# A change to a kernel

A Trainium2 kernel in raw Bass. Each change is traced through the code before it is run; then its result is given, and at the end why.

## The inputs

From the reference program:

~~~python
D_MODEL = 1024
BATCH = 1
SEQ = 256
DEPTH = 2
N_A = DEPTH // 2
N_B = DEPTH - N_A
D_FF = 2816
D_RNN = 1280
N_GATE_BLOCKS = 5
GATE_BW = D_RNN // N_GATE_BLOCKS
CONV_WIDTH = 4
LRU_C = 8.0
N_HEADS = 16
HEAD_DIM = D_MODEL // N_HEADS
DILATION_PAIRS = ((128, 1), (512, 4), (2048, 16))
N_GROUPS = len(DILATION_PAIRS)
DEEPNORM_ALPHA = float((2 * DEPTH) ** 0.25)
DEEPNORM_BETA = float((8 * DEPTH) ** -0.25)
LN_EPS = 1e-5
NEG_INF = -1e30
N_META = 16
CHUNK = 128
PAD = (-N_META) % CHUNK
RET_HEADS = 4
RET_DK = 48
RET_DV = 96
RET_QK = RET_HEADS * RET_DK
RET_W = RET_HEADS * RET_DV
POOL_WINDOWS = (2, 4, 8, 16)
POOL_GROUP = 64
POOL_W = len(POOL_WINDOWS) * POOL_GROUP
FOX_HEADS = 6
FOX_DH = 64
FOX_W = FOX_HEADS * FOX_DH
D_MIX = RET_W + POOL_W + FOX_W
IN_SPLITS = (RET_QK, RET_QK, RET_W, RET_W, POOL_W, FOX_W, FOX_W, FOX_W, FOX_HEADS)
D_IN = sum(IN_SPLITS)
D_FF_2 = -(-8 * D_MODEL // (3 * 256)) * 256
ROPE_BASE = 10000.0
NEG_INF_2 = -1e30
def setup_inputs(seed=0):
    out = dict(first_inputs(seed))
    for name, value in second_inputs(seed + 1).items():
        if name != "x":
            out[name + "_2"] = value
    return out
def setup_inputs(seed=0):
    import zlib
    import numpy as np
    out = dict(_drawn_inputs(seed))
    spreads = {}
    factors = {'rg_conv_b': 5.294,
     'rg_gate_b': 8.0,
     'ln_emb_g_2': 5.212,
     'ln_emb_b_2': 5.05,
     'ret_gn_g_2': 8.0,
     'ln1_g_2': 3.87,
     'ln1_b_2': 3.765,
     'ln2_g_2': 4.111,
     'ln2_b_2': 3.903}
    for name, (base, spread) in spreads.items():
        noise = np.random.default_rng([zlib.crc32(name.encode()), seed]).standard_normal(out[name].shape)
        drawn = base * np.exp(spread * noise) if base else spread * noise
        out[name] = __import__('jax').numpy.asarray(drawn.astype(out[name].dtype))
    for name, factor in factors.items():
        out[name] = (out[name] * factor).astype(out[name].dtype)
    return out
~~~

## The kernel

This version passes the check below. Parts that the changes do not touch are left out, as marked.

~~~python
import numpy as np
import concourse.bass as bass
from concourse import mybir
P = 128
D = 1024
KD = D // P
SEQ = 256
META = 16
TOK = SEQ + META
FF = 2816
KF = FF // P
HALF_F = KF // 2
RNN = 1280
KR = RNN // P
# ... lines 15 to 17 left out
U_BEHIND = {("u", 2): (0,), ("u", 3): (1,), ("u", 4): (2,), ("u", 5): (3,), ("u", 6): (4, 5), ("u", 7): (6,), ("u", 8): (7,),
            ("u", 9): (8,), ("gate", 3): (9,)}
RG_VECTOR = [("y", m) for m in range(1, 6)]
H_PARTS = ((0, 5), (5, 8), (8, 10))
CONV = 4
HEADS = 16
GROUPS = 3
PAIRS = HEADS // 2
HD = 64
DILATIONS = ((128, 1), (512, 4), (2048, 16))
SCORES = P + SEQ
RET_HEADS, RET_DK, RET_DV = 4, 48, 96
HALF_DK = RET_DK // 2
POOL_WINDOWS = (2, 4, 8, 16)
POOL_PAD = max(POOL_WINDOWS)
FOX_HEADS, FOX_W = 6, 384
LOGIT_ROW = RET_DV
# ... lines 35 to 40 stand in the diff
CHUNK = HALF_F * P
QT = (112, 96, 64)
QT_AT = (0, 112, 208)
KEY_COLS = tuple(TOK - a for a in QT_AT)
KEY_AT = (0, TOK, TOK + KEY_COLS[1])
KEYS_ALL = sum(KEY_COLS)
FOX_COLS = tuple(a + n for a, n in zip(QT_AT, QT))
FOX_AT = (0, FOX_COLS[0], FOX_COLS[0] + FOX_COLS[1])
FOX_SCORES = sum(FOX_COLS)
MIX_K = RET_HEADS + 2 + 3
WIN_TILES = 22
ROT0, VR0, GATE0, POOL0, FOX0 = 0, 4, 7, 11, 13
N_LN = 11
C_G, C_B = 0, N_LN * KD
C_CW = 2 * N_LN * KD
C_CB = C_CW + CONV * KR
C_GB = C_CB + KR
# ... lines 58 to 94 left out
def build(nc, x_in, meta_in, par_in, con_in, bias_in, con2_in, poolw_in, weights, out):
    fp32, fp32r = mybir.dt.float32, mybir.dt.float32r
    ALU, ACT = mybir.AluOpType, mybir.ActivationFunctionType
    AX = mybir.AxisListType
    stages = plan()
    by_name = {st.name: st for st in stages}
    first = -(-nc.sbuf_base // 32) * 32
    slab_bytes = nc.sbuf_usable_end - first - 64
    slab = nc.sbuf_tensor("slab", [P, slab_bytes // 4], fp32)
    slab.__enter__()
    cursor = [first]
    def place(name, free, dtype=fp32):
        t = nc.alloc_sbuf_tensor_at(name, [P, *free], dtype, offset=cursor[0])
        cursor[0] += -(-4 * int(np.prod(free)) // 32) * 32
        assert cursor[0] <= first + slab_bytes, name
        return t
    raw = [place(f"raw{i}", [CHUNK]) for i in range(SLOTS)]
    whi = [place(f"whi{i}", [CHUNK], fp32r) for i in range(SLOTS)]
    wlo = [place(f"wlo{i}", [CHUNK], fp32r) for i in range(SLOTS)]
    x_hi = place("x_hi", [KD, TOK], fp32r)
    x_lo = place("x_lo", [KD, TOK], fp32r)
    ax = place("ax", [KD, TOK])
    r_at = cursor[0]
    r = place("r", [KD, TOK])
    sq_at = cursor[0]
    sq = place("sq", [KD, TOK])
    hhi_at = cursor[0]
    h_hi = place("h_hi", [KF, TOK], fp32r)
    hlo_at = cursor[0]
    h_lo = place("h_lo", [KF, TOK], fp32r)
    con = place("con", [3 * P])
    ident, ones_d, ones_head = con[:, 0:P], con[:, P:2 * P], con[:, 2 * P:3 * P]
    par = place("par", [N_PAR])
# ... lines 128 to 137 stand in the diff
    prod = place("prod", [2, TOK])
    spc = place("spc", [KR])
    nspc = place("nspc", [KR])
    lser = place("lser", [5, KR])
    mix_at = cursor[0]
    uc = place("uc", [KR, SEQ])
    dec = place("dec", [KR, SEQ])
    tnh = place("tnh", [KR, SEQ])
    ybr = place("ybr", [KR, SEQ])
    cursor[0] = mix_at
    kT = place("kT", [KD, SEQ])
    v_tok = place("v_tok", [2, D])
    qT = place("qT", [2, GROUPS, SEQ])
    dist = place("dist", [GROUPS, SCORES])
    s_at = place("s_at", [2, GROUPS, SCORES])
    nmax = place("nmax", [2, 2])
# ... lines 154 to 191 left out
    psum = nc.psum_tensor("psum", [P, 8, 512], fp32)
    ps = psum.__enter__()
    sems = []
    def sem(name):
        s = nc.semaphore(name)
        sems.append(s)
        return s.__enter__()
# ... lines 199 to 204 left out
    raw_landed = [sem(f"raw_landed{i}") for i in range(SLOTS)]
    w_hi_done = sem("w_hi_done")
    w_lo_done = sem("w_lo_done")
    chunk_used = sem("chunk_used")
    acc_free = sem("acc_free")
    x_hi_done = sem("x_hi_done")
    x_ready = sem("x_ready")
    ax_done = sem("ax_done")
    gate_done = sem("gate_done")
    h_hi_done = sem("h_hi_done")
    h_ready = sem("h_ready")
    mean_done = sem("mean_done")
    shift_done = sem("shift_done")
    shifted = sem("shifted")
    ax_shifted = sem("ax_shifted")
    xc_done = sem("xc_done")
# ... lines 221 to 232 stand in the diff
    dve_step = sem("dve_step")
    act_step = sem("act_step")
    ser_e = sem("ser_e")
    spc_done = sem("spc_done")
    u_raw = sem("u_raw")
    pad_zero = sem("pad_zero")
    conv_done = sem("conv_done")
    u_hi_done = sem("u_hi_done")
    u_ready = sem("u_ready")
    tanh_done = sem("tanh_done")
    iu_done = sem("iu_done")
    dec_done = sem("dec_done")
    a2_done = sem("a2_done")
    v_arg = sem("v_arg")
    v_root = sem("v_root")
    gelu_done = sem("gelu_done")
# ... lines 249 to 310 left out
        return *at(st, i, j + AHEAD), cols
    norms = [("out0", SEQ, "x"), ("rg_out", SEQ, "x"), ("out1", SEQ, "x"), ("out2", SEQ, "x"),
             ("o", SEQ, "x"), ("out3", SEQ, "y"), ("emb", TOK, "x"), ("mixo0", TOK, "x"),
             ("out4", TOK, "x"), ("mixo1", SEQ, "x"), ("out5", SEQ, "y")]
    norm_no = {name: n for n, (name, _, _) in enumerate(norms)}
    version, versions = {"start": 0}, 1
    for name, _, kind in norms:
        if kind == "x":
            version[name] = versions
            versions += 1
    tok0 = lambda T: TOK - T
    x_of = {}
    now = "start"
    for st in stages:
        x_of[st.name] = version[now]
        if st.name in norm_no:
# ... lines 327 to 333 stand in the diff
    acc = lambda bank, T: ps[:, bank, 0:T]
    h_base = [KF * f for f in range(6)]
    @block.sync
    def _(sp):
        def load(st, i, j, first=False):
            n, slot, _ = at(st, i, j)
            if not first:
                sp.wait_ge(w_lo_done, n - SLOTS + 1)
            sp.dma_start(raw[slot][:, 0:st.cols], weights[st.name][SLOTS * i + j]).then_inc(raw_landed[slot], 16)
        for st in stages:
            start = 0
            if st.n0 == 0:
                for j in range(SLOTS):
                    load(st, 0, j, first=True)
                    if j < 2:
                        half = slice(KD // 2 * j, KD // 2 * (j + 1))
# ... lines 350 to 380 left out
    def _(pe):
        def products(slot, tile, hi, lo, bank, T, start, stop, rows=P):
            w = slice(tile * P, (tile + 1) * P)
            nc.tensor.matmul(acc(bank, T), whi[slot][0:rows, w], hi, start=start, stop=False)
            nc.tensor.matmul(acc(bank, T), whi[slot][0:rows, w], lo, start=False, stop=False)
            return nc.tensor.matmul(acc(bank, T), wlo[slot][0:rows, w], hi, start=False, stop=stop)
        def x_tile(k, T):
            return x_hi[:, k, tok0(T):TOK], x_lo[:, k, tok0(T):TOK]
        def from_x(st, i, j, bank, behind, arriving=False):
            T = tokens[st.name]
# ... lines 391 to 393 left out
            for k in range(KD):
                if arriving:
                    pe.wait_ge(x_ready, k + 1)
                last = products(slot, k, *x_tile(k, T), bank, T, k == 0, k == KD - 1)
            last.then_inc(chunk_used, 1)
        def first_chunks(st):
            T = tokens[st.name]
# ... lines 401 to 417 left out
        def from_h(st, i, j, tiles, ready=None, begun=None):
            first = isinstance(i, int) and i == 0
            todo = [k for k in range(tiles) if not (begun and first and j < 2 and k in begun)]
# ... lines 421 to 423 left out
            for n, k in enumerate(todo):
                if ready and j == 0 and first:
# ... lines 426 to 429 left out
        def h_products(st, i, j, k, start, stop):
            T = tokens[st.name]
# ... lines 432 to 439 left out
        def keep_warm(count):
            for _ in range(count):
                nc.tensor.matmul(acc(7, SEQ), h_hi[:, 0, 0:P], h_hi[:, 0, 0:SEQ], start=True, stop=True)
        def shift(st, i, j):
            if isinstance(i, int) and i == 0 and j == (2 if st.chunks == 2 * KD else 1):
                T = tokens[st.name]
                pe.wait_ge(inputs_in, 32)
                pe.wait_ge(acc_free, st.u0 + 1)
                nc.tensor.matmul(acc(7, T), ones_d, r[:, 0, tok0(T):TOK], start=True, stop=True).then_inc(shift_done, 1)
        def ffn(f):
            st = by_name[f"in{f}"]
            all_from_x(st, lambda i, j: 2 * i + (st.u0 + j // 2 - 1))
            so = by_name[f"out{f}"]
            T = tokens[so.name]
            def half(i, j):
                n, slot, _ = at(so, i, j)
                if j % 2 == 0:
                    pe.wait_ge(acc_free, 2 * i + (so.u0 + j // 2 - 1))
                pe.wait_ge(w_lo_done, n + 1)
                for t in range(HALF_F):
                    k = (j % 2) * HALF_F + t
                    if t == 0 or k >= KF - 2:
                        pe.wait_ge(h_ready, h_base[f] + (HALF_F if k == 0 else KF - 2 if t == 0 else k + 1))
                    last = products(slot, t, h_hi[:, k, 0:T], h_lo[:, k, 0:T], j // 2, T, k == 0, k == KF - 1)
                last.then_inc(chunk_used, 1)
                shift(so, i, j)
            steps(pe, so.chunks, half, start=1)
        def layer_norm(name):
# ... lines 468 to 509 stand in the diff
            first_chunks(st)
            dense = [s for s, (kind, _) in enumerate(RG_ORDER) if kind != "gate"]
            for s in range(FIRST, st.chunks):
                kind, b = RG_ORDER[s]
                i, j = s // SLOTS, s % SLOTS
                if kind != "gate":
                    c = dense.index(s)
                    from_x(st, i, j, c % 4, st.u0 + (dense[c - 4] + 1 if c >= 4 else 0))
                    continue
                n, slot, _ = at(st, i, j)
                pe.wait_ge(w_lo_done, n + 1)
                if b:
                    pe.wait_ge(acc_free, st.u0 + RG_ORDER.index(("gate", b - 1)) + 1)
                pe.wait_ge(u_ready, 2 * b + 2)
                for m in range(4):
                    for k in range(2):
# ... lines 526 to 533 left out
            def ready(k):
                for n, (first, _) in enumerate(H_PARTS):
                    if k == first:
                        pe.wait_ge(rg_ready, n + 1)
            steps(pe, so.chunks, lambda i, j: from_h(so, i, j, KR, ready=ready, begun=early))
        def keys_values():
# ... lines 540 to 542 left out
            for t in range(2):
                for m in range(KD):
                    last = nc.tensor.transpose(ps[:, 4 + 2 * t + m // 4, (m % 4) * P:(m % 4 + 1) * P],
                                               sq[:, m, t * P:(t + 1) * P], ident)
            last.then_inc(vT_done, 1)
        def attention():
# ... lines 549 to 556 left out
            def scores(a):
# ... lines 558 to 561 left out
                for g in range(GROUPS):
                    nc.tensor.matmul(ps[:, 2 + g, 0:P], qT[rows, hp % 2, g, 0:P], kT[rows, hp, 0:P], start=True, stop=True)
                    last = nc.tensor.matmul(ps[:, 2 + g, P:SCORES], qT[rows, hp % 2, g, P:SEQ], kT[rows, hp, :],
                                            start=True, stop=True)
                last.then_inc(scored, 1)
            def transposed(a):
# ... lines 568 to 570 left out
                for n in range(SCORES // P):
                    last = nc.tensor.transpose(ps[:, 5, n * P:(n + 1) * P], s_at[:, a % 2, 0, n * P:(n + 1) * P], ident)
                last.then_inc(pT_done, 1)
            def values(a):
                hp, e = a // 2, a % 2
                o = ps[HD * e:HD * (e + 1), 6 + hp % 2, :]
# ... lines 577 to 579 left out
                col = slice(HD * a, HD * (a + 1))
                nc.tensor.matmul(o[:, 0:SEQ], v_tok[:, 0, col], pT[:, a % 2, 0:SEQ], start=True, stop=False)
                nc.tensor.matmul(o[:, P:SEQ], v_tok[:, 1, col], pT[:, a % 2, SEQ:SEQ + P],
# ... lines 583 to 615 left out
        def hybrid(l):
# ... lines 617 to 628 left out
            def fox_scores(h):
# ... lines 630 to 639 left out
                for q, (bank, c) in enumerate(((b, 0), (b, FOX_AT[1]), (b + 1, 0))):
                    n = FOX_COLS[q]
                    o = ps[0:QT[q], bank, c:c + n]
# ... lines 643 to 646 left out
            def fox_transposed(h):
# ... lines 648 to 650 left out
                for k in range(3):
                    for q in range(k, 3):
                        to, c = KEY_AT[k] + QT_AT[q] - QT_AT[k], FOX_AT[q] + QT_AT[k]
                        last = nc.tensor.transpose(ps[0:QT[k], 4, to:to + QT[q]], s_fox[0:QT[q], b, c:c + QT[k]],
                                                   con[0:QT[q], 0:QT[q]])
                last.then_inc(pT_done, 1)
            def by_values(o, v, col, weights_t):
                for k in range(3):
                    last = nc.tensor.matmul(o[:, QT_AT[k]:TOK], v[0:QT[k], k, col],
                                            weights_t[0:QT[k], KEY_AT[k]:KEY_AT[k] + KEY_COLS[k]], start=k == 0, stop=k == 2)
                return last
            def fox_values(h):
                o = ps[HD * (h % 2):HD * (h % 2 + 1), 5, :]
# ... lines 664 to 666 left out
            def transposes(src, tiles, dst_bank):
                for t in range(3):
                    for m in range(tiles):
                        last = nc.tensor.transpose(ps[0:QT[t], dst_bank[t][0], dst_bank[t][1] + m * P:dst_bank[t][1] + (m + 1) * P],
                                                   src[:, m, token_tiles(t)], ident)
# ... lines 672 to 674 left out
            def ret_scores(h):
# ... lines 676 to 681 left out
                for k in range(3):
                    o = ps[0:QT[k], 2 + h % 2, KEY_AT[k]:KEY_AT[k] + KEY_COLS[k]]
# ... lines 684 to 687 left out
            def ret_values(h):
# ... lines 689 to 692 left out
                o = ps[0:RET_DV, out_bank[h], :]
                by_values(o, vr_tok, slice(RET_DV * h, RET_DV * (h + 1)), s_fox[:, h % 2, 0:KEYS_ALL]).then_inc(ret_o, 1)
            def ret_means(h):
                pe.wait_ge(ret_osb, RET_HEADS * l + h + 1)
                nc.tensor.matmul(ps[0:RET_DV, out_bank[h], 0:TOK], ones_head[0:RET_DV, 0:RET_DV], osb[0:RET_DV, h, :],
                                 start=True, stop=True).then_inc(ret_mean, 1)
            def ret_variance(h):
                pe.wait_ge(ret_sq, RET_HEADS * l + h + 1)
                heads = con2[0:RET_DV, B_HEAD + RET_HEADS * h:B_HEAD + RET_HEADS * (h + 1)]
                nc.tensor.matmul(ps[0:RET_HEADS, 2, 0:TOK], heads, sqh[0:RET_DV, h % 2, :],
                                 start=h == 0, stop=h == RET_HEADS - 1).then_inc(ret_var, 1)
            def ret_spread(h):
                pe.wait_ge(ret_rstd, l + 1)
                nc.tensor.matmul(ps[0:RET_DV, out_bank[h], 0:TOK], con2[0:RET_HEADS, B_EXP + h * P:B_EXP + h * P + RET_DV],
                                 std4[0:RET_HEADS, :], start=True, stop=True).then_inc(ret_bc, 1)
            def pool_products():
                pe.wait_ge(pool_done, l + 1)
                pe.wait_ge(ret_std, l + 1)
                for m in range(2):
                    last = nc.tensor.matmul(acc(2 + m, TOK), poolw[:, l, m, :], w_b[:, m, POOL_PAD:], start=True, stop=True)
# ... lines 713 to 760 left out
        for _ in range(8):
            nc.tensor.matmul(acc(7, SEQ), sums[:, 0, 0:P], sums[:, 0, 0:SEQ], start=True, stop=True)
# ... lines 763 to 775 left out
        layer_norm("emb")
# ... lines 777 to 782 left out
    def _(act):
        own = [0]
        def link(ins):
            own[0] += 1
            ins.then_inc(act_step, 1)
# ... lines 788 to 797 left out
        def round_ahead(st, i, j, count=1):
            if st.name in behind_norm and isinstance(i, int) and i == 0:
# ... lines 800 to 802 left out
                for k in range((0, 0, 2, 5)[j], (0, 2, 5, KD)[j]):
                    nc.scalar.activation(ax[:, k, t], r[:, k, t], ACT.Identity, scale=ALPHA,
                                         bias=ab[:, KD * n + k:KD * n + k + 1]).then_inc(ax_done, 1)
# ... lines 806 to 808 left out
        def before_norm(st):
            nc.scalar.activation(spare[:, :], eps[:, :], ACT.Sqrt)
# ... lines 811 to 826 left out
        def ffn(f):
            st = by_name[f"in{f}"]
            T = tokens[st.name]
            def step(i, j):
# ... lines 831 to 833 left out
                if j % 2 == 0:
# ... lines 835 to 837 left out
                    nc.scalar.activation(sgate[:, j // 2, 0:T], acc(j, T), ACT.Silu).then_inc(gate_done, 1)
# ... lines 839 to 847 left out
        def square(st, i, j):
            T = tokens[st.name]
            t = slice(tok0(T), TOK)
            if isinstance(i, int) and i + j == 0:
                return
            if isinstance(i, int) and i + j == 1:
                act.wait_ge(shifted, norm_stages.index(st.name) + 1)
                nc.scalar.activation(sq[:, 0, t], r[:, 0, t], ACT.Square).then_inc(sq_done, 1)
            act.wait_ge(acc_free, i + (st.u0 + j + 1))
            nc.scalar.activation(sq[:, i + j, t], r[:, i + j, t], ACT.Square).then_inc(sq_done, 1)
        def squares(st):
            def step(i, j):
                m = SLOTS * i + j
                round_ahead(st, i, j)
                if m == st.chunks - 1:
                    before_norm(st)
                if m:
                    square(st, 0, m - 1)
            steps(act, st.chunks, step)
            square(st, 0, st.chunks - 1)
        def layer_norm(name):
# ... lines 869 to 887 stand in the diff
            b = lambda k: par[:, C_B + KD * n + k:C_B + KD * n + k + 1]
            for k in range(KD):
                act.wait_ge(xn_done, KD * n + k + 1)
                if kind == "x":
                    nc.scalar.activation(x_hi[:, k, t], r[:, k, t], ACT.Identity, bias=b(k)).then_inc(x_hi_done, 1)
                else:
                    nc.scalar.activation(r[:, k, t], r[:, k, t], ACT.Identity, bias=b(k)).then_inc(y_done, 1)
            last_norm[:] = n, t
        def recurrent():
            st = by_name["rg"]
            col = lambda c, k: par[:, c + k:c + k + 1]
            def round_u(m):
                act.wait_ge(conv_done, m + 1)
                nc.scalar.activation(h_hi[:, KR + m, 0:SEQ], uc[:, m, :], ACT.Copy).then_inc(u_hi_done, 1)
            def tanh(m):
                nc.scalar.activation(tnh[:, m, :], dec[:, m, :], ACT.Tanh, scale=spc[:, m:m + 1]).then_inc(tanh_done, 1)
# ... lines 904 to 906 left out
            def decay_squared(half):
# ... lines 908 to 910 left out
                nc.scalar.activation(a2[:, :, :], dec[:, 5 * half:5 * half + 5, :], ACT.Square).then_inc(a2_done, 1)
            def root(half):
                c = slice(5 * half, 5 * half + 5)
                act.wait_ge(v_arg, half + 1)
                nc.scalar.activation(tnh[:, c, :], tnh[:, c, :], ACT.Sqrt).then_inc(v_root, 1)
            def gelu(part):
                first, end = H_PARTS[part]
                act.wait_ge(acc_free, st.u0 + RG_ORDER.index(("y", end - 1)) + 1)
                nc.scalar.activation(ybr[:, first:end, :], ybr[:, first:end, :], ACT.Gelu_apprx_tanh).then_inc(gelu_done, 1)
            def round_result(part):
                first, end = H_PARTS[part]
                act.wait_ge(rg_prod, part + 1)
                nc.scalar.activation(h_hi[:, first:end, 0:SEQ], dec[:, first:end, :], ACT.Copy).then_inc(rg_hi, 1)
            act.wait_ge(pad_zero, 1)
            for s, (kind, m) in enumerate(RG_ORDER):
# ... lines 926 to 949 left out
                if kind == "u":
                    bank = acc((m % 4), SEQ)
                    if m >= 2:
                        act.wait_ge(conv_done, m - 1)
                    nc.scalar.activation(upad[:, m % 2, CONV - 1:], bank, ACT.Copy).then_inc(u_raw, 1)
                    nc.scalar.activation(uc[:, m, :], bank, ACT.Identity, scale=col(C_CW, (CONV - 1) * KR + m),
                                         bias=col(C_CB, m)).then_inc(acc_free, 1)
                elif kind == "gate":
                    for d in range(2):
                        nc.scalar.activation(dec[:, 2 * m + d, :], acc(4 + d, SEQ), ACT.Sigmoid, bias=col(C_GB, 2 * m + d))
                    for d in range(2):
                        last = nc.scalar.activation(ybr[:, 2 * m + d, :], acc(6 + d, SEQ), ACT.Sigmoid,
                                                    bias=col(C_GB, KR + 2 * m + d))
                    last.then_inc(acc_free, 1)
                else:
                    act.wait_ge(iu_done, m // 2 + 1)
                    nc.scalar.activation(ybr[:, m, :], acc((KR + m) % 4, SEQ), ACT.Copy).then_inc(acc_free, 1)
# ... lines 967 to 970 left out
        def keys_values():
            st = by_name["kv"]
            for s in range(2 * KD):
                round_ahead(st, s // SLOTS, s % SLOTS)
                act.wait_ge(chunk_used, st.n0 + s + 1)
                dst = kT[:, s, :] if s < KD else sq[:, s - KD, 0:SEQ]
                nc.scalar.activation(dst, acc(s % SLOTS, SEQ), ACT.Copy).then_inc(acc_free, 1)
            act.wait_ge(vT_done, 1)
            for t in range(2):
                for half in range(2):
                    nc.scalar.activation(v_tok[:, t, 512 * half:512 * half + 512], ps[:, 4 + 2 * t + half, :],
                                         ACT.Copy).then_inc(v_copied, 1)
        def attention():
            st = by_name["q"]
            def query(s):
# ... lines 986 to 990 left out
                nc.scalar.activation(qT[:, hp % 2, s % GROUPS, :], acc(two_banks(s), SEQ), ACT.Copy,
                                     scale=float(HD) ** -0.5).then_inc(acc_free, 1)
            def exps(a):
                act.wait_ge(nmax_done, a + 1)
                b = a % 2
                nc.scalar.activation(s_at[:, b, :, 0:P], s_at[:, b, :, 0:P], ACT.Exp,
                                     bias=nmax[:, b, 0:1], accum_out=den[:, b, 0:1])
                nc.scalar.activation(s_at[:, b, :, P:], s_at[:, b, :, P:], ACT.Exp,
                                     bias=nmax[:, b, 1:2], accum_out=den[:, b, 1:2]).then_inc(probs, 1)
            def copy_transposed(a):
# ... lines 1001 to 1003 left out
                nc.scalar.activation(pT[:, a % 2, :], ps[:, 5, 0:SCORES], ACT.Copy).then_inc(pT_copied, 1)
            def round_output(hp):
                act.wait_ge(pv_done, 2 * hp + 2)
                nc.scalar.activation(h_hi[:, hp, 0:SEQ], acc(6 + hp % 2, SEQ), ACT.Copy).then_inc(at_hi, 1)
# ... lines 1008 to 1026 left out
        def hybrid(l):
# ... lines 1028 to 1030 left out
            def tile(s):
                src = acc(two_banks(s), TOK)
# ... lines 1033 to 1037 left out
                elif s < POOL0:
                    if s == GATE0:
                        bf = par[lr, C_BF + l:C_BF + l + 1]
                        nc.scalar.activation(sgate[lr, 0, :], ps[lr, two_banks(s), 0:TOK], ACT.Identity, bias=bf).then_inc(fx_done, 1)
                        link(nc.scalar.activation(sgate[lr, 1, :], ps[lr, two_banks(s), 0:TOK], ACT.Abs, bias=bf))
# ... lines 1043 to 1055 left out
            def exps(h):
                act.wait_ge(nmax_done, HEADS + f0 + h + 1)
                b = h % 2
                for q, (c, n, m) in enumerate(zip(FOX_AT, FOX_COLS, QT)):
                    last = nc.scalar.activation(s_fox[0:m, b, c:c + n], s_fox[0:m, b, c:c + n], ACT.Exp,
                                                bias=nmax_f[0:m, b, q:q + 1], accum_out=den_f[0:m, b, q:q + 1])
                last.then_inc(probs, 1)
            def copy_transposed(h):
# ... lines 1064 to 1066 left out
                for k in range(3):
                    c = slice(KEY_AT[k], KEY_AT[k] + KEY_COLS[k])
                    last = nc.scalar.activation(pT_fox[0:QT[k], h % 2, c], ps[0:QT[k], 4, c], ACT.Copy)
                last.then_inc(pT_copied, 1)
            def round_output(hp):
                act.wait_ge(pv_done, HEADS + f0 + 2 * hp + 2)
                nc.scalar.activation(h_hi[:, RET_HEADS + 2 + hp, :], acc(5, TOK), ACT.Copy).then_inc(at_hi, 1)
            def copy_values(n, dst, banks):
                cols = FOX_W
                act.wait_ge(vt2_done, 2 * l + n + 1)
                for t in range(3):
                    last = nc.scalar.activation(dst[0:QT[t], t, 0:cols], ps[0:QT[t], banks[t], 0:cols], ACT.Copy)
# ... lines 1079 to 1081 left out
            for s in range(WIN_TILES):
# ... lines 1083 to 1087 left out
                if 3 <= n < 3 + RET_HEADS:
                    h = n - 3
                    act.wait_ge(ret_o, RET_HEADS * l + h + 1)
                    nc.scalar.activation(osb[hd, h, :], ps[hd, out_bank[h], 0:TOK], ACT.Copy).then_inc(ret_osb, 1)
                if 5 <= n < 5 + RET_HEADS:
# ... lines 1093 to 1096 left out
                    nc.scalar.activation(sqh[hd, h % 2, :], osb[hd, h, :], ACT.Square).then_inc(ret_sq, 1)
# ... lines 1098 to 1100 left out
                if n == 9:
                    act.wait_ge(ret_var, RET_HEADS * (l + 1))
                    nc.scalar.activation(std4[0:RET_HEADS, :], ps[0:RET_HEADS, 2, 0:TOK], ACT.Sqrt,
                                         bias=eps[0:RET_HEADS, 0:1]).then_inc(ret_std, 1)
                if n == 12:
                    act.wait_ge(pool_mm, l + 1)
                    for m in range(2):
                        nc.scalar.activation(h_hi[:, RET_HEADS + m, :], acc(2 + m, TOK), ACT.Copy,
# ... lines 1109 to 1133 left out
        layer_norm("emb")
# ... lines 1135 to 1140 left out
    def _(dve):
        own = [0]
        def link(ins):
            own[0] += 1
            ins.then_inc(dve_step, 1)
            dve.wait_ge(dve_step, own[0])
        V = nc.vector
        f = lambda ap: ap.bitcast(fp32)
        def rest_of_chunk(n, slot, rnd, cols):
            dve.wait_ge(w_hi_done, n + 1)
            V.tensor_tensor(wlo[slot][:, 0:cols], raw[slot][:, 0:cols], f(whi[slot][:, 0:cols]),
                            ALU.subtract).then_inc(w_lo_done, 1)
# ... lines 1153 to 1160 left out
        def log1p(part, e, s, s2, p):
            if part == 0:
                link(V.tensor_scalar(s, e, 2.0, None, ALU.add))
                link(V.reciprocal(s, s))
            elif part == 1:
                link(V.tensor_tensor(s, s, e, ALU.mult))
                link(V.tensor_tensor(s2, s, s, ALU.mult))
                link(V.tensor_scalar(p, s2, 1.0 / 17, None, ALU.mult))
            else:
                for odd in ((15, 13), (11, 9), (7, 5), (3,))[part - 2]:
                    link(V.scalar_tensor_tensor(p, p, 1.0 / odd, s2, ALU.add, ALU.mult))
        def start():
            V.memset(sums[:, :, :], 0.0).then_inc(zeros, 1)
            link(V.memset(eps[:, :], LN_EPS))
            dve.sem_inc(acc_free, SLOTS)
            rest_of_chunk(0, 0, 0, stages[0].cols)
            for k in range(KD):
                dve.wait_ge(x_hi_done, k + 1)
                V.tensor_tensor(x_lo[:, k, META:TOK], r[:, k, META:TOK], f(x_hi[:, k, META:TOK]),
                                ALU.subtract).then_inc(x_ready, 1)
                if k == 1:
                    rest_of_chunk(1, 1, 0, stages[0].cols)
        def parameters(part):
# ... lines 1184 to 1187 left out
            if part == 3:
                link(V.scalar_tensor_tensor(s, p, 1.0, s, ALU.add, ALU.mult))
                link(V.tensor_scalar(s2, par[:, C_LAM:C_LAM + KR], -1.0, 0.0, ALU.mult, ALU.max))
                link(V.scalar_tensor_tensor(s, s, 2.0, s2, ALU.mult, ALU.add))
                link(V.tensor_scalar(nspc[:, :], s, -8.0, None, ALU.mult))
                V.tensor_scalar(spc[:, :], s, 8.0, None, ALU.mult).then_inc(spc_done, 1)
        def ffn(fn):
            st = by_name[f"in{fn}"]
            T = tokens[st.name]
            h0 = h_base[fn]
            def step(i, j):
# ... lines 1199 to 1201 left out
                if j % 2:
# ... lines 1203 to 1206 left out
                    V.tensor_tensor(prod[:, b, 0:T], sgate[:, b, 0:T], acc(j, T), ALU.mult).then_inc(acc_free, 1)
# ... lines 1208 to 1210 left out
                    V.tensor_tensor(h_lo[:, p, 0:T], prod[:, b, 0:T], f(h_hi[:, p, 0:T]),
                                    ALU.subtract).then_inc(h_ready, 1)
# ... lines 1213 to 1220 left out
        def new_sums(st):
            dve.wait_ge(ax_done, KD * (x_of[st.name] + 1))
            link(V.memset(sums[:, :, :], 0.0))
        def add_tile(st, i, j, bank, chunks_used, scale):
            T = tokens[st.name]
            t = slice(tok0(T), TOK)
            m = i + j
            first = isinstance(i, int) and m == 0
            last = isinstance(i, int) and m == KD - 1
            def less_shift(tile, signal):
                return V.scalar_tensor_tensor(tile, acc(7, T), float(-KD), tile, ALU.mult, ALU.add).then_inc(signal, 1)
            def add_square(late):
                dve.wait_ge(sq_done, i + (KD * norm_no[st.name] + j - late + 1))
                return V.tensor_tensor(sums[:, 1, t], sums[:, 1, t], sq[:, i + (j - late), t], ALU.add)
            if isinstance(i, int) and m == 1:
                dve.wait_ge(shift_done, norm_stages.index(st.name) + 1)
                less_shift(r[:, 0, t], shifted)
                dve.wait_ge(shifted, norm_stages.index(st.name) + 1)
                V.tensor_tensor(sums[:, 0, t], sums[:, 0, t], r[:, 0, t], ALU.add)
            if not first:
                less_shift(ax[:, m, t], ax_shifted)
                dve.wait_ge(ax_shifted, i + ((KD - 1) * norm_stages.index(st.name) + j))
# ... lines 1243 to 1245 left out
            elif not first and not (isinstance(i, int) and m == 1):
                add_square(2)
            if last and st.next:
                rest_of_chunk(*ahead(st.next, 0, 0))
            dve.wait_ge(chunk_used, chunks_used)
            V.scalar_tensor_tensor(r[:, m, t], acc(bank, T), scale, ax[:, m, t], ALU.mult, ALU.add).then_inc(acc_free, 1)
            if not first and not last:
                dve.wait_ge(acc_free, i + (st.u0 + j + 1))
                V.tensor_tensor(sums[:, 0, t], sums[:, 0, t], r[:, m, t], ALU.add)
        def add_to_ax(st):
            new_sums(st)
            def step(i, j):
                rest_ahead(st, i, j)
                add_tile(st, SLOTS * i, j, j, SLOTS * i + (st.n0 + j + 1), 1.0)
            steps(dve, st.chunks, step)
        def layer_norm(name):
# ... lines 1262 to 1268 stand in the diff
            dve.wait_ge(mean_done, n + 1)
            if name == "emb":
                for k in range(0, KD, 2):
                    centre(k)
                for k in range(2, KD, 2):
                    dve.wait_ge(sq_done, KD * n + k + 2)
# ... lines 1275 to 1300 stand in the diff
                    V.scalar_tensor_tensor(x_lo[:, k - 1, t], r[:, k - 1, t], par[:, c:c + 1], f(x_hi[:, k - 1, t]),
                                           ALU.add, ALU.subtract).then_inc(x_ready, 1)
            if name != "out3":
                nxt = by_name["out3" if name == "emb" else name].next
                if nxt:
                    rest_of_chunk(*ahead(nxt, 0, 1))
        def recurrent():
            st = by_name["rg"]
            V.memset(upad[:, :, 0:CONV - 1], 0.0).then_inc(pad_zero, 1)
            def rest_of_u(m):
                dve.wait_ge(u_hi_done, m + 1)
                V.tensor_tensor(h_lo[:, KR + m, 0:SEQ], uc[:, m, :], f(h_hi[:, KR + m, 0:SEQ]), ALU.subtract).then_inc(u_ready, 1)
            def convolve(m):
                dve.wait_ge(u_raw, m + 1)
                dve.wait_ge(acc_free, st.u0 + RG_ORDER.index(("u", m)) + 1)
                for j in range(CONV - 1):
                    ins = V.scalar_tensor_tensor(uc[:, m, :], upad[:, m % 2, j:j + SEQ],
                                                 par[:, C_CW + j * KR + m:C_CW + j * KR + m + 1], uc[:, m, :], ALU.mult, ALU.add)
                    if j < CONV - 2:
                        link(ins)
                ins.then_inc(conv_done, 1)
            def gate_input(b):
                dve.wait_ge(acc_free, st.u0 + RG_ORDER.index(("gate", b)) + 1)
                c = slice(2 * b, 2 * b + 2)
                V.tensor_tensor(uc[:, c, :], uc[:, c, :], ybr[:, c, :], ALU.mult).then_inc(iu_done, 1)
            def root_argument(half):
                c = slice(5 * half, 5 * half + 5)
                dve.wait_ge(a2_done, half + 1)
                V.scalar_tensor_tensor(tnh[:, c, :], a2[:, :, :], 1.0, tnh[:, c, :], ALU.add, ALU.mult).then_inc(v_arg, 1)
            def scan(half):
                c = slice(5 * half, 5 * half + 5)
                dve.wait_ge(v_root, half + 1)
                link(V.tensor_tensor(uc[:, c, :], uc[:, c, :], tnh[:, c, :], ALU.mult))
                for m in range(5 * half, 5 * half + 5):
                    V.tensor_tensor_scan(tnh[:, m, :], dec[:, m, :], uc[:, m, :], 0.0, ALU.mult, ALU.add).then_inc(dve_step, 1)
                    own[0] += 1
            def product(part):
# ... lines 1338 to 1340 left out
                V.tensor_tensor(dec[:, c, :], tnh[:, c, :], ybr[:, c, :], ALU.mult).then_inc(rg_prod, 1)
            def rest_of_result(part):
                first, end = H_PARTS[part]
                dve.wait_ge(rg_hi, part + 1)
                V.tensor_tensor(h_lo[:, first:end, 0:SEQ], dec[:, first:end, :], f(h_hi[:, first:end, 0:SEQ]),
                                ALU.subtract).then_inc(rg_ready, 1)
            for s, (kind, m) in enumerate(RG_ORDER):
                if (kind, m) in RG_VECTOR:
# ... lines 1349 to 1352 left out
                    V.tensor_tensor(wlo[slot][:, 0:cols], raw[slot][:, 0:cols], f(whi[slot][:, 0:cols]),
                                    ALU.subtract).then_inc(w_lo_done, 1)
# ... lines 1355 to 1381 left out
        def attention():
# ... lines 1383 to 1385 left out
            def bias_max(a):
# ... lines 1387 to 1391 left out
                V.scalar_tensor_tensor(s_at[:, b, :, :], dist[:, :, :], slope, ps[:, 2:2 + GROUPS, 0:SCORES],
                                       ALU.mult, ALU.add).then_inc(biased, 1)
# ... lines 1394 to 1396 left out
            def sum_groups(a):
                b = a % 2
                dve.wait_ge(probs, a + 1)
                V.reciprocal(rden[:, b, :], den[:, b, :])
# ... lines 1401 to 1403 left out
                V.tensor_scalar(s_at[:, b, 0, 0:P], s_at[:, b, 0, 0:P], rden[:, b, 0:1], None, ALU.mult)
                V.tensor_scalar(s_at[:, b, 0, P:], s_at[:, b, 0, P:], rden[:, b, 1:2], None, ALU.mult).then_inc(probs_ready, 1)
            def rest_of_output(hp):
                dve.wait_ge(at_hi, hp + 1)
                V.tensor_tensor(h_lo[:, hp, 0:SEQ], acc(6 + hp % 2, SEQ), f(h_hi[:, hp, 0:SEQ]), ALU.subtract).then_inc(at_ready, 1)
# ... lines 1409 to 1427 left out
        def hybrid(l):
# ... lines 1429 to 1434 left out
            def cumulative_logits(part):
# ... lines 1436 to 1441 left out
                link(V.scalar_tensor_tensor(s, p, 1.0, s, ALU.add, ALU.mult))
                link(V.tensor_scalar(s2, sgate[lr, 0, :], 0.0, None, ALU.min))
                link(V.scalar_tensor_tensor(s, s, -2.0, s2, ALU.mult, ALU.add))
                V.tensor_tensor_scan(frow[lr, 1, :], con2[lr, B_ONE:B_ONE + TOK], s, 0.0, ALU.mult, ALU.add).then_inc(c_done, 1)
            def mask_max(h):
                b = h % 2
                n_all = HEADS + f0 + h
                bank = 2 if b == 0 else 6
# ... lines 1450 to 1452 left out
                for q, at in enumerate(((bank, 0), (bank, FOX_AT[1]), (bank + 1, 0))):
                    c, n, m = FOX_AT[q], FOX_COLS[q], QT[q]
                    ins = V.tensor_tensor(s_fox[0:m, b, c:c + n], ps[0:m, at[0], at[1]:at[1] + n],
                                          con2[0:m, B_MASK + c:B_MASK + c + n], ALU.add)
                ins.then_inc(biased, 1)
                dve.wait_ge(biased, n_all + 1)
                for q, (c, n, m) in enumerate(zip(FOX_AT, FOX_COLS, QT)):
                    ins = V.tensor_reduce(nmax_f[0:m, b, q:q + 1], s_fox[0:m, b, c:c + n], AX.X, ALU.max, negate=True)
                ins.then_inc(nmax_done, 1)
            def normalise(h):
                b = h % 2
                dve.wait_ge(probs, HEADS + f0 + h + 1)
                for q in range(3):
                    ins = V.reciprocal(rden_f[0:QT[q], b, q:q + 1], den_f[0:QT[q], b, q:q + 1])
                link(ins)
                for q, (c, n, m) in enumerate(zip(FOX_AT, FOX_COLS, QT)):
                    s = s_fox[0:m, b, c:c + n]
                    ins = V.tensor_scalar(s, s, rden_f[0:m, b, q:q + 1], None, ALU.mult)
                ins.then_inc(probs_ready, 1)
            def rest_of_output(hp):
                dve.wait_ge(at_hi, PAIRS + 3 * l + hp + 1)
                k = RET_HEADS + 2 + hp
                V.tensor_tensor(h_lo[:, k, :], acc(5, TOK), f(h_hi[:, k, :]), ALU.subtract).then_inc(at_ready, 1)
            def rotate(which):
# ... lines 1477 to 1479 left out
                for half, (p, q, op) in enumerate(((cos, sin, ALU.subtract), (sin, cos, ALU.add))):
                    V.tensor_tensor(rtmp[:, 0, :], x1, p, ALU.mult)
                    link(V.tensor_tensor(rtmp[:, 1, :], x2, q, ALU.mult))
                    ins = V.tensor_tensor(rot[:, 2 * which + half, :], rtmp[:, 0, :], rtmp[:, 1, :], op)
                    ins.then_inc(rot_done, 1)
                    dve.wait_ge(rot_done, 4 * l + 2 * which + half + 1)
            def pool(part):
# ... lines 1487 to 1490 left out
                if part == 1:
                    cnt = con2[:, B_CNT:B_CNT + 2 * TOK].rearrange("p (m t) -> p m t", m=2)
                    link(V.tensor_tensor(w_b[:, :, tok], w_b[:, :, tok], cnt, ALU.mult))
                    V.tensor_tensor(w_b[:, :, tok], w_b[:, :, tok], up[:, :, tok], ALU.subtract).then_inc(pool_done, 1)
# ... lines 1495 to 1504 left out
            def decay(h):
# ... lines 1506 to 1510 left out
                for k in range(3):
                    at = slice(KEY_AT[k], KEY_AT[k] + KEY_COLS[k])
                    ins = V.tensor_tensor(s_fox[0:QT[k], h % 2, at], ps[0:QT[k], 2 + h % 2, at],
                                          k2(c, KEYS_ALL)[0:QT[k], at], ALU.mult)
                ins.then_inc(ret_d, 1)
            out_bank = (4, 5, 6, 7)
            hd = slice(0, RET_DV)
            def centre(h):
                dve.wait_ge(ret_mean, RET_HEADS * l + h + 1)
                V.tensor_tensor(osb[hd, h, :], osb[hd, h, :], ps[hd, out_bank[h], 0:TOK], ALU.subtract).then_inc(ret_xc, 1)
            def gated(h):
# ... lines 1522 to 1525 left out
                link(V.scalar_tensor_tensor(osb[hd, h, :], osb[hd, h, :], par[hd, c:c + 1], ps[hd, out_bank[h], 0:TOK], ALU.mult, ALU.mult))
                link(V.tensor_tensor(osb[hd, h, :], osb[hd, h, :], gsb[hd, h, :], ALU.mult))
                V.tensor_copy(h_hi[hd, h, :], osb[hd, h, :]).then_inc(ret_hi, 1)
                dve.wait_ge(ret_hi, n + 1)
                V.tensor_tensor(h_lo[hd, h, :], osb[hd, h, :], f(h_hi[hd, h, :]), ALU.subtract).then_inc(ret_ready, 1)
            for s in range(WIN_TILES):
# ... lines 1532 to 1542 left out
                if 4 <= n < 4 + RET_HEADS:
                    centre(n - 4)
                if n in (8, 9):
                    pool(n - 8)
                if n == 10:
                    dve.wait_ge(ret_std, l + 1)
                    V.reciprocal(std4[0:RET_HEADS, :], std4[0:RET_HEADS, :]).then_inc(ret_rstd, 1)
                if n == 12:
                    for m in range(2):
                        dve.wait_ge(pool_hi, 2 * l + m + 1)
                        V.scalar_tensor_tensor(h_lo[:, RET_HEADS + m, :], acc(2 + m, TOK),
                                               par[:, C_PS + 2 * l + m:C_PS + 2 * l + m + 1], f(h_hi[:, RET_HEADS + m, :]),
                                               ALU.mult, ALU.subtract).then_inc(pool_ready, 1)
# ... lines 1556 to 1578 left out
        layer_norm("emb")
# ... lines 1580 to 1589 left out
def constants():
# ... lines 1591 to 1597 left out
    bias = np.full((P, GROUPS, SCORES), far, np.float32)
    for g, (window, dilation) in enumerate(DILATIONS):
        seen = (dist >= 0) & (dist <= window) & (dist % dilation == 0)
        b = np.where(seen, -dist, far)
        bias[:, g, :P] = b[:P, :P]
        bias[:, g, P:] = b[P:]
# ... lines 1604 to 1627 left out
    for n, w in enumerate(POOL_WINDOWS):
        rows = slice(64 * (n % 2), 64 * (n % 2) + 64)
        c2[rows, B_CNT + (n // 2) * TOK:B_CNT + (n // 2 + 1) * TOK] = 1.0 / np.minimum(np.arange(TOK) + 1, w)
    return con.reshape(P, 3 * P), bias, c2
# ... lines 1632 to 1659 left out
def kernel(**inputs):
# ... lines 1661 to 1704 left out
    con, bias, con2 = constants()
    feature_major = lambda v: np.ascontiguousarray(v.reshape(-1, KD, P).transpose(2, 1, 0))
    arrays = {"x": feature_major(a["x"][0]), "meta": feature_major(a["meta_2"]), "par": par, "con": con,
              "bias": bias, "con2": con2, "poolw": poolw}
# ... lines 1709 to 1712 left out
    build(nc, d["x"], d["meta"], d["par"], d["con"], d["bias"], d["con2"], d["poolw"],
# ... lines 1714 to 1716 left out
~~~

## The check

Each version is built for the chip and then run in the instruction-level simulator with its race detector on. The run must end, and the outputs must be finite and agree with the reference within bounds. A version can fail by a data race, a semaphore race, a deadlock, NaN or inf, wrong values, a read of memory that it has not written, or a refusal by the build. The simulator fills memory that was never written with NaN and refuses most reads of bytes that still belong to an earlier tile.

## Change 1, to the kernel above

~~~diff
--- before.py
+++ after.py
@@ -35,6 +35,8 @@
 LAYERS_2 = 2
 ALPHA = float(4.0 ** 0.25)
 LN_EPS = 1e-5
+WARM = 26
+CENTRED_AT = (1, 3, 5)
 SLOTS = 4
 FIRST = 2
 AHEAD = 2
@@ -128,10 +130,7 @@
     ab = place("ab", [N_LN * KD])
     eps = place("eps", [1])
     sums = place("sums", [2, TOK])
-    msq = place("msq", [3])
-    var_t = place("var_t", [3])
-    std_t = place("std_t", [3])
-    rstd_t = place("rstd_t", [3])
+    rstd = sums[:, 1, :]
     spare = place("spare", [1])
     frow = place("frow", [2, TOK])
     sgate = place("sgate", [2, TOK])
@@ -221,12 +220,11 @@
     emb_squares = sem("emb_squares")
     sums_done = sem("sums_done")
     stat_done = sem("stat_done")
+    sq_done = sem("sq_done")
     msq_done = sem("msq_done")
-    sq_done = sem("sq_done")
     var_ready = sem("var_ready")
     std_done = sem("std_done")
     rstd_done = sem("rstd_done")
-    spread = sem("spread")
     xn_done = sem("xn_done")
     y_done = sem("y_done")
     out_landed = sem("out_landed")
@@ -327,7 +325,6 @@
             now = st.name if st.name in version else "emb"
     tokens = {st.name: SEQ if st.n0 < by_name["mix0"].n0 or st.n0 > by_name["mix1"].n0 else TOK for st in stages}
     h_at = lambda st: META if st.name == "mixo1" else 0
-    token_starts = lambda T: [tok0(T) + min(t * P, T - P) for t in range(-(-T // P))]
     two_banks = lambda s: s % 2
     norm_stages = [x[0] for x in norms if x[0] != "emb"]
     behind_norm = {a.next.name for a in stages if a.name in norm_no and a.next}
@@ -468,42 +465,26 @@
             n = norm_no[name]
             T = norms[n][1]
             t = slice(tok0(T), TOK)
-            starts = token_starts(T)
-            started = []
-            def means(tile, first=False, last=False):
-                return nc.tensor.matmul(acc(4, T), ones_d, tile[:, t], start=first, stop=last)
-            def token_means(tile, col, last=False):
-                for m, c in enumerate(starts):
-                    ins = nc.tensor.matmul(ps[:, 5, col + m:col + m + 1], tile[:, c:c + P], ones_d[:, 0:1],
-                                           start=not started, stop=last and m == len(starts) - 1, skip_group_check=True)
-                    started.append(1)
-                return ins
+            def means(bank, tile, first=False, last=False):
+                return nc.tensor.matmul(acc(bank, T), ones_d, tile[:, t], start=first, stop=last)
             if name == "emb":
                 pe.wait_ge(xc_done, 4 * n)
                 for k in range(KD):
                     pe.wait_ge(y_done, k + 1)
-                    ins = means(r[:, k, :], k == 0, k == KD - 1)
+                    ins = means(4, r[:, k, :], k == 0, k == KD - 1)
                 ins.then_inc(mean_done, 1)
                 pe.wait_ge(emb_squares, 1)
-                ins = token_means(sums[:, 1, :], 4, True)
+                ins = means(5, sums[:, 1, :], True, True)
             else:
                 pe.wait_ge(sums_done, norm_stages.index(name) + 1)
-                means(sums[:, 0, :], first=True)
-                token_means(sums[:, 0, :], 0)
-                token_means(sums[:, 1, :], 4)
+                means(4, sums[:, 0, :], first=True)
+                means(5, sums[:, 1, :], first=True)
                 pe.wait_ge(acc_free, by_name[name].u0 + by_name[name].units)
-                means(r[:, KD - 1, :], last=True).then_inc(mean_done, 1)
-                token_means(r[:, KD - 1, :], 0)
+                means(4, r[:, KD - 1, :], last=True).then_inc(mean_done, 1)
                 pe.wait_ge(sq_done, KD * (n + 1))
-                ins = token_means(sq[:, KD - 1, :], 4, True)
+                ins = means(5, sq[:, KD - 1, :], last=True)
             ins.then_inc(stat_done, 1)
-            keep_warm(6)
-            pe.wait_ge(rstd_done, n + 1)
-            for m, c in enumerate(starts):
-                ins = nc.tensor.matmul(ps[:, 6, c - starts[0]:c - starts[0] + P], rstd_t[:, m:m + 1].broadcast_to([P, P]),
-                                       ident, start=True, stop=True)
-            ins.then_inc(spread, 1)
-            keep_warm(12)
+            keep_warm(WARM)
         def recurrent():
             st, so = by_name["rg"], by_name["rg_out"]
             pe.wait_ge(acc_free, st.u0)
@@ -869,19 +850,18 @@
             n = norm_no[name]
             _, T, kind = norms[n]
             t = slice(tok0(T), TOK)
-            nt = len(token_starts(T))
             if name == "emb":
                 for k in range(KD):
                     act.wait_ge(xc_done, 4 * n + k // 2 + 1)
                     nc.scalar.activation(sq[:, k, :], r[:, k, :], ACT.Square).then_inc(sq_done, 1)
-            act.wait_ge(stat_done, n + 1)
             if name == "emb":
-                nc.scalar.activation(std_t[:, 0:nt], ps[:, 5, 4:4 + nt], ACT.Sqrt, bias=eps[:, 0:1]).then_inc(std_done, 1)
+                act.wait_ge(stat_done, n + 1)
+                nc.scalar.activation(rstd[:, t], acc(5, T), ACT.Sqrt, bias=eps[:, 0:1]).then_inc(std_done, 1)
             else:
-                ns = norm_stages.index(name)
-                nc.scalar.activation(msq[:, 0:nt], ps[:, 5, 0:nt], ACT.Square).then_inc(msq_done, 1)
-                act.wait_ge(var_ready, ns + 1)
-                nc.scalar.activation(std_t[:, 0:nt], var_t[:, 0:nt], ACT.Sqrt, bias=eps[:, 0:1]).then_inc(std_done, 1)
+                act.wait_ge(mean_done, n + 1)
+                nc.scalar.activation(rstd[:, t], acc(4, T), ACT.Square).then_inc(msq_done, 1)
+                act.wait_ge(var_ready, norm_stages.index(name) + 1)
+                nc.scalar.activation(rstd[:, t], rstd[:, t], ACT.Sqrt, bias=eps[:, 0:1]).then_inc(std_done, 1)
             nxt = None if name == "out3" else by_name["out3" if name == "emb" else name].next
             if nxt:
                 round_chunk(*ahead(nxt, 0, 1))
@@ -1262,7 +1242,6 @@
             n = norm_no[name]
             _, T, kind = norms[n]
             t = slice(tok0(T), TOK)
-            nt = len(token_starts(T))
             def centre(k):
                 mean = acc(4, T).unsqueeze(1).broadcast_to([P, 2, T])
                 V.tensor_tensor(r[:, k:k + 2, t], r[:, k:k + 2, t], mean, ALU.subtract).then_inc(xc_done, 1)
@@ -1275,26 +1254,23 @@
                     link(V.tensor_tensor(sq[:, 0:2, :], sq[:, 0:2, :], sq[:, k:k + 2, :], ALU.add))
                 V.tensor_tensor(sums[:, 1, :], sq[:, 0, :], sq[:, 1, :], ALU.add).then_inc(emb_squares, 1)
             else:
+                dve.wait_ge(msq_done, norm_stages.index(name) + 1)
+                dve.wait_ge(stat_done, n + 1)
+                V.tensor_tensor(rstd[:, t], acc(5, T), rstd[:, t], ALU.subtract).then_inc(var_ready, 1)
                 centre(0)
-                ns = norm_stages.index(name)
-                dve.wait_ge(msq_done, ns + 1)
-                V.tensor_tensor(var_t[:, 0:nt], ps[:, 5, 4:4 + nt], msq[:, 0:nt], ALU.subtract).then_inc(var_ready, 1)
             dve.wait_ge(std_done, n + 1)
-            V.reciprocal(rstd_t[:, 0:nt], std_t[:, 0:nt]).then_inc(rstd_done, 1)
-            if name != "emb":
-                centre(2)
-                centre(4)
-            dve.wait_ge(spread, n + 1)
-            dve.wait_ge(xc_done, 4 * n + 3)
+            V.reciprocal(rstd[:, t], rstd[:, t]).then_inc(rstd_done, 1)
+            dve.wait_ge(rstd_done, n + 1)
+            dve.wait_ge(xc_done, 4 * n + 1)
             v = version.get(name, 0)
             for k in range(KD + 1):
-                if k == 2 and name != "emb":
-                    centre(6)
-                if k == 6:
-                    dve.wait_ge(xc_done, 4 * n + 4)
+                if name != "emb" and k in CENTRED_AT:
+                    centre(2 + 2 * CENTRED_AT.index(k))
+                if k in (2, 4, 6):
+                    dve.wait_ge(xc_done, 4 * n + k // 2 + 1)
                 if k < KD:
                     V.scalar_tensor_tensor(r[:, k, t], r[:, k, t], par[:, C_G + KD * n + k:C_G + KD * n + k + 1],
-                                           acc(6, T), ALU.mult, ALU.mult).then_inc(xn_done, 1)
+                                           rstd[:, t], ALU.mult, ALU.mult).then_inc(xn_done, 1)
                 if k and kind == "x":
                     c = C_B + KD * n + k - 1
                     dve.wait_ge(x_hi_done, KD * v + k)
~~~

### Trace

1. Hunks in order.
 - Constants `WARM = 26` and `CENTRED_AT = (1, 3, 5)` are added.
 - `msq`, `var_t`, `std_t`, `rstd_t` go; `rstd = sums[:, 1, :]` becomes a view of the square sums.
 - `sq_done` is declared one line earlier; `spread` goes, and so does `token_starts`.
 - PE `layer_norm`: per-token column means in bank 5 become a full `[P, T]` matmul through `ones_d`; the bank 6 spread and the `rstd_done` wait go; `keep_warm(6)` and `keep_warm(12)` become `keep_warm(26)`.
 - ACT: Square of `acc(4, T)` into `rstd` after `mean_done`; Sqrt in place after `var_ready`; for emb, Sqrt of `acc(5, T)` into `rstd`.
 - DVE: waits `msq_done` and `stat_done`, subtracts in place, centres pair 0, takes the reciprocal in place, then centres the other pairs inside the k loop; the scale operand moves from `acc(6, T)` to `rstd[:, t]`.

2. Names and shapes. `sums` is `[2, TOK]` fp32, so `sums[:, 1, :]` is `[P, 272]`, and `rstd[:, t]` slices a view just as `ones_head[0:RET_DV, 0:RET_DV]` does. `acc(5, T)` takes 272 × 4 = 1088 bytes of a 2048-byte bank. The ones matmul puts the same sum on all 128 partitions, so `rstd` needs no spread. Whether a left-out line still names `token_starts` or `spread` cannot be seen; no printed line does. Space shrinks.

3. Does ACT overwrite `sums[:, 1]` while PE still reads it? For a non-emb norm, PE issues `means(4, sums[:, 0, :], first=True)`, `means(5, sums[:, 1, :], first=True)`, then `means(4, r[:, KD - 1, :], last=True).then_inc(mean_done, 1)`. ACT does `act.wait_ge(mean_done, n + 1)` before the Square writes `rstd`. The increment sits on a later matmul, and the Trainium skill's TensorE page states that matmuls start and complete in program order. The `sums[:, 1]` read is therefore over when `mean_done` rises. DVE's last additions to `sums` come before `sums_done`, which PE awaited; the lines placing that increment are left out, but PE already read both rows behind it.

4. PSUM collisions, which the skill's PSUM page says arise per bank and quadrant, reads against reads included. ACT reads bank 4 in the Square. DVE's `centre(0)` also reads bank 4, and DVE could have passed its own `mean_done` wait at the same moment. However, `dve.wait_ge(msq_done, norm_stages.index(name) + 1)` stands ahead of both the subtract and `centre(0)`, so ACT's read has finished. Meanwhile PE writes bank 5 with `means(5, sq[:, KD - 1, :], last=True)`: another bank. DVE reads bank 5 only after `stat_done`, and ACT's second instruction reads SBUF alone. `keep_warm` writes bank 7. No pair meets.

5. Accumulation groups. Bank 4 opens with start on `sums[:, 0]` and closes on `r[:, 7]`; bank 5 opens on `sums[:, 1]` and closes on `sq[:, 7]`. A start clears its own bank only, so the interleaving is harmless. For emb, `means(5, sums[:, 1, :], True, True)` is one matmul. Bank 4 then receives k = 0..7 with start at 0 and stop at 7.

6. The chain over `rstd`, traced for out0 (n = 0, ns = 0). ACT Square raises `msq_done` to 1. DVE waits for it and for `stat_done` 1, writes `acc(5) - rstd` and raises `var_ready` to 1. ACT waits `var_ready` 1, takes Sqrt and raises `std_done` to 1. DVE waits it, takes the reciprocal, raises `rstd_done` and waits for that itself before the first scaling: the same-engine read after write is covered. The subtract has one PSUM and one SBUF input, and ACT and DVE never write `rstd` at once. For out3 (n = 5, ns = 5) the counts are 6 throughout. Emb (n = 6) raises `std_done` and `rstd_done` to 7 but neither `msq_done` nor `var_ready`; for mixo0 (n = 7, ns = 6), `msq_done` and `var_ready` reach 7 while `std_done` reaches 8. All indices agree.

7. Centring loop, n = 0. `centre(0)` gives `xc_done` 1, awaited. k = 0 scales `r[0]`. k = 1: `centre(2)` gives 2, then `r[1]` is scaled. k = 2 waits 2. k = 3: `centre(4)` gives 3; k = 4 waits 3. k = 5: `centre(6)` gives 4; k = 6 waits 4. k = 8 only finishes `x_lo[7]`. Every tile is centred once and before its scaling. Emb centres all four pairs beforehand, so `xc_done` stands at 28 and the waits for 25 to 28 are met.

8. `centre(6)` now writes `r[:, 6:8]` late. Its older readers include PE's mean of `r[:, 7]` and ACT's square of it; `stat_done` follows both, since PE waits `sq_done` KD*(n+1). Pair centring touches no tile that ACT has been handed through `xn_done`.

9. Removed PE wait: can the next stage touch bank 4 while `centre(6)` reads it at k = 5? By then `x_ready` has advanced by four, so early chunk products may run. Their exact bank lines in `first_chunks` are left out. Printed uses for the next stages are `c % 4`, `s % SLOTS`, `two_banks(s)` and `acc(j, T)`, all in 0..3. Later users of banks 4 and 5, such as the gates behind `u_ready`, need DVE work that follows `centre(6)`. Out3 is followed by emb, whose bank 4 start waits `xc_done` 4 * 6 = 24, all of out3's centring.

10. Bank 5 reuse: emb's matmul waits `emb_squares`, raised by DVE after it read out3's bank 5. Emb's ACT read of bank 5 precedes `std_done`, which DVE awaited before all later signals. Closed.

11. Reuse of `sums`. At emb, DVE writes `sums[:, 1, :]` behind linked additions that follow out3's scalings; ACT's overwrite waits `stat_done`, after PE's read. In `add_to_ax`, `new_sums` clears both rows with a linked memset, after `ax_done` and behind DVE's last scaling. So leftover rstd values are not added there. The `attention` and `hybrid` callers are left out, but sums not reset would already have accumulated from norm to norm.

12. `keep_warm(26)` reads `h_hi[:, 0]` from the place where the old `keep_warm(6)` began, and later FFN writes to it need products that PE issues afterwards. Bank 7 was last read by `less_shift` on tile 7, ahead of the final `acc_free` that PE awaited.

13. Deadlock: ACT needs `mean_done` (PE), DVE needs `msq_done` and `stat_done`, PE needs `sq_done`, raised by ACT squares issued before the norm. No cycle. Values: the same shifted variance and `ones_d` weights as before.

14. Nothing printed fails. The riskiest new access is ACT's write over `sums[:, 1]`, closed by `act.wait_ge(mean_done, n + 1)` behind an in-order later matmul; the remaining doubt lies in left-out lines. The forecast is a pass.

Verdict before the run: it passes the check (chance of passing: 90 in 100).

### Result

The version passed the check.

## Why change 1 passed

A near version failed with a data race:

~~~text
PsumBankConflict: PSUM bank conflict (core 0): Activation READ(psum) and the earlier DVE READ(psum) both use PSUM bank 4, partitions 0-31, and nothing orders them: the earlier instruction is DVE instruction #188 and engine Activation is only synchronized with DVE instructions through #187.
Prior Instruction I-13811 : DVE TensorTensor wait:S[mean_done]>=1 out=[dt.float32@r_64_set+16:[[2176, 128], [272, 2], [1, 256]]] in=[dt.float32@r_64_set+16:[[2176, 128], [272, 2], [1, 256]], dt.float32@psum_set+2048:[[4096, 128], [0, 2], [1, 256]]] op=AluOpType.subtract  update:S[xc_done]++1
[cut]
~~~

From that version to this one:

~~~diff
--- before.py
+++ after.py
@@ -37,5 +37,5 @@
 LN_EPS = 1e-5
 WARM = 26
-CENTRED_AT = (2, 4)
+CENTRED_AT = (1, 3, 5)
 SLOTS = 4
 FIRST = 2
@@ -221,6 +221,6 @@
     sums_done = sem("sums_done")
     stat_done = sem("stat_done")
+    sq_done = sem("sq_done")
     msq_done = sem("msq_done")
-    sq_done = sem("sq_done")
     var_ready = sem("var_ready")
     std_done = sem("std_done")
@@ -1255,19 +1255,17 @@
                 V.tensor_tensor(sums[:, 1, :], sq[:, 0, :], sq[:, 1, :], ALU.add).then_inc(emb_squares, 1)
             else:
-                centre(0)
-                ns = norm_stages.index(name)
-                dve.wait_ge(msq_done, ns + 1)
+                dve.wait_ge(msq_done, norm_stages.index(name) + 1)
                 dve.wait_ge(stat_done, n + 1)
                 V.tensor_tensor(rstd[:, t], acc(5, T), rstd[:, t], ALU.subtract).then_inc(var_ready, 1)
-                centre(2)
+                centre(0)
             dve.wait_ge(std_done, n + 1)
             V.reciprocal(rstd[:, t], rstd[:, t]).then_inc(rstd_done, 1)
             dve.wait_ge(rstd_done, n + 1)
-            dve.wait_ge(xc_done, 4 * n + 2)
+            dve.wait_ge(xc_done, 4 * n + 1)
             v = version.get(name, 0)
             for k in range(KD + 1):
                 if name != "emb" and k in CENTRED_AT:
-                    centre(4 + 2 * CENTRED_AT.index(k))
-                if k in (4, 6):
+                    centre(2 + 2 * CENTRED_AT.index(k))
+                if k in (2, 4, 6):
                     dve.wait_ge(xc_done, 4 * n + k // 2 + 1)
                 if k < KD:
~~~

The easiest break is PSUM bank 4. The change moves ACT's Square from the old bank 5 columns to `acc(4, T)`, which `centre` also reads through `mean = acc(4, T)`. Both engines pass on `mean_done`, so that semaphore does not order them against each other.

The line that keeps it right is `dve.wait_ge(msq_done, norm_stages.index(name) + 1)`, now ahead of `centre(0)`. `msq_done` rides on the Square itself, so bank 4 is free of ACT before DVE touches it.

The near version issued `centre(0)` first and waited for `msq_done` afterwards. Its message fits: I-13811 is a DVE subtract with `wait:S[mean_done]>=1`, reading psum element 2048, which is 4 × 512 or bank 4, and updating `xc_done`. ACT was synchronised only through DVE #187, while the subtract is #188. The ACT instruction is cut from the message; it is likely the Square.

The rule comes from the message and from the Trainium skill's PSUM page: two engines on one bank and quadrant collide, reads against reads included. In the starting kernel `centre(0)` also stood before the `msq_done` wait, but there the Square read `ps[:, 5, 0:nt]`, a different bank.

The trace in hindsight. Step 4 decided it: it asked whether `centre(0)` and the Square meet in bank 4 and closed that with the `msq_done` wait, the very ordering whose absence failed the near version.

Recounted: `xc_done` 25 to 28 for emb, `msq_done` 7 and `std_done` 8 at mixo0, and four `x_ready` increments before `centre(6)`.

Step 3 (where `sums_done` is raised), step 9 (banks in `first_chunks`) and step 11 (the resets of `sums` in `attention` and `hybrid`) rested partly on left-out lines. The pass settles these for the simulator's checks only; a run on the chip is not run.

To carry over. When a change moves a statistic's read into a PSUM bank that another engine also reads, check that one reader is ordered behind the other, for instance by a wait on a semaphore raised by the other reader's instruction. A shared wait on the matmul that filled the bank does not order the two reads.
